# A change to a kernel

A Trainium2 kernel in raw Bass. Each change is traced through the code before it is run; then its result is given, and at the end why.

## The inputs

From the reference program:

~~~python
D_MODEL = 1024
BATCH = 1
SEQ = 256
DEPTH = 2
CHUNK = 64
N_META = 16
Q_BLOCK = 128
EPS = 1e-6
ROPE_THETA = 10000.0
RET_HEADS = 4
RET_QK_DIM = 128
RET_V_DIM = 128
RET_QK_W = RET_HEADS * RET_QK_DIM
RET_WIDTH = RET_HEADS * RET_V_DIM
MLA_HEADS = 4
MLA_NOPE = 128
MLA_ROPE = 64
MLA_V = 128
MLA_Q_RANK = 256
MLA_KV_RANK = 128
MLA_WIDTH = MLA_HEADS * MLA_V
MIX_WIDTH = RET_WIDTH + MLA_WIDTH
IN_SIZES = (RET_QK_W, RET_QK_W, RET_WIDTH, RET_WIDTH, MLA_Q_RANK, MLA_KV_RANK, MLA_ROPE)
D_IN = sum(IN_SIZES)
IN_SPLITS = tuple(int(s) for s in np.cumsum(IN_SIZES)[:-1])
D_FF = 3584
N_EXPERTS = 8
TOP_K = 2
N_DENSE = (DEPTH + 1) // 2
N_MOE = DEPTH // 2
kernel_name = "hybrid_retention_mla_moe_chunk_causal"
_drawn_inputs = setup_inputs
def setup_inputs(seed: int = 0) -> dict:
    key = jax.random.key(seed)
    ks = jax.random.split(key, 24)
    f32 = jnp.float32
    def nrm(k, shape, fan_in):
        return jax.random.normal(k, shape, f32) * (fan_in ** -0.5)
    def gain(k, shape):
        return 1.0 + 0.02 * jax.random.normal(k, shape, f32)
    return {
        "x": jax.random.normal(ks[0], (BATCH, SEQ, D_MODEL), f32),
        "meta_tokens": jax.random.normal(ks[1], (N_META, D_MODEL), f32),
        "attn_norm": gain(ks[2], (DEPTH, D_MODEL)),
        "w_in": nrm(ks[3], (DEPTH, D_MODEL, D_IN), D_MODEL),
        "q_norm": gain(ks[4], (DEPTH, MLA_Q_RANK)),
        "w_uq": nrm(ks[5], (DEPTH, MLA_Q_RANK, MLA_HEADS * (MLA_NOPE + MLA_ROPE)), MLA_Q_RANK),
        "kv_norm": gain(ks[6], (DEPTH, MLA_KV_RANK)),
        "w_ukv": nrm(ks[7], (DEPTH, MLA_KV_RANK, MLA_HEADS * (MLA_NOPE + MLA_V)), MLA_KV_RANK),
        "ret_out_gain": gain(ks[8], (DEPTH, RET_WIDTH)),
        "mla_out_gain": gain(ks[9], (DEPTH, MLA_WIDTH)),
        "w_out": nrm(ks[10], (DEPTH, MIX_WIDTH, D_MODEL), MIX_WIDTH),
        "ffn_norm": gain(ks[11], (DEPTH, D_MODEL)),
        "dense_w_gate": nrm(ks[12], (N_DENSE, D_MODEL, D_FF), D_MODEL),
        "dense_w_up": nrm(ks[13], (N_DENSE, D_MODEL, D_FF), D_MODEL),
        "dense_w_down": nrm(ks[14], (N_DENSE, D_FF, D_MODEL), D_FF),
        "router_w": nrm(ks[15], (N_MOE, D_MODEL, N_EXPERTS), D_MODEL),
        "moe_w_gate": nrm(ks[16], (N_MOE, N_EXPERTS, D_MODEL, D_FF), D_MODEL),
        "moe_w_up": nrm(ks[17], (N_MOE, N_EXPERTS, D_MODEL, D_FF), D_MODEL),
        "moe_w_down": nrm(ks[18], (N_MOE, N_EXPERTS, D_FF, D_MODEL), D_FF),
        "final_norm": gain(ks[19], (D_MODEL,)),
    }
def setup_inputs(seed=0):
    import zlib
    import numpy as np
    out = dict(_drawn_inputs(seed))
    spreads = {}
    factors = {'ret_out_gain': 4.641, 'final_norm': 8.163, 'q_norm': 3.572, 'ffn_norm': 3.396}
    for name, (base, spread) in spreads.items():
        noise = np.random.default_rng([zlib.crc32(name.encode()), seed]).standard_normal(out[name].shape)
        drawn = base * np.exp(spread * noise) if base else spread * noise
        out[name] = __import__('jax').numpy.asarray(drawn.astype(out[name].dtype))
    for name, factor in factors.items():
        out[name] = (out[name] * factor).astype(out[name].dtype)
    return out
~~~

## The kernel

This version passes the check below. Parts that the changes do not touch are left out, as marked.

~~~python
from contextlib import ExitStack
import numpy as np
import concourse.bass as bass
from concourse import mybir
F32 = mybir.dt.float32
F32R = mybir.dt.float32r
I32 = mybir.dt.int32
ALU = mybir.AluOpType
ACT = mybir.ActivationFunctionType
AX = mybir.AxisListType
P = 128
D = 1024
DK = D // P
META = 16
# ... lines 15 to 18 left out
HEADS = 4
QR, KVR = 256, 128
ROPE = 64
SCALE = (P + ROPE) ** -0.5
DFF = 3584
EXPERTS = 8
CAP = 96
TOK = 32
TILES_OF = CAP // TOK
SMALL = CAP - TOK
BIG = 1e30
SCRATCH = 13632
GAIN_AT = 10144
UNIT = 2048
SLOTS = 6
HSLOTS = 3
MOE_SLOTS = SLOTS + 2 * HSLOTS + 4
UQ_COLS, UKV_COLS = 1536, 1024
DECAY, MASK = 384, 416
T1_COLS, T2_COLS = HEADS * DECAY + MASK, L
ATTN_UNITS = 18
CHUNKS = DFF // 256
FFN_UNITS = 3 * CHUNKS
DENSE_AT = ATTN_UNITS
ATTN1_AT = ATTN_UNITS + FFN_UNITS
MOE_AT = 2 * ATTN_UNITS + FFN_UNITS
FF_GROUPS = 4
FQ = DFF // (4 * FF_GROUPS)
FF_TILES = 4 * FQ // P
EXPERT_UNITS = FF_GROUPS * (DK + (FF_TILES + 1) // 2)
N_UNITS = MOE_AT + EXPERTS * EXPERT_UNITS
ROUNDS = -(-FRAMES // CAP)
PASSES = ROUNDS * EXPERTS
SLOT_COLS = PASSES + 1
UP_BANKS = [(0, 1, 2), (3, 4, 0), (1, 2, 3), (4, 0, 1)]
DOWN_BANKS = (5, 6, 7)
U_UQ, U_UKV, U_RV, U_RG, U_T1, U_RG2, U_T2, U_WO = 6, 7, 8, 10, 11, 12, 13, 14
G_ATTN, G_FFN, G_RET, G_MLA, G_Q, G_KV, G_COLS = 0, 16, 32, 40, 48, 52, 54
C_COS, C_SIN, C_COS64, C_SIN64 = 0, L, 2 * L, 3 * L
C_ID = 4 * L
C_TRI, C_IOTA = C_ID + P, C_ID + 2 * P
C_LOW = C_IOTA + P
C_ROW = C_LOW + EXPERTS * EXPERTS
C_QUARTER = C_ROW + HEADS * P
# ... lines 63 to 69 stand in the diff
PROB_TILES = [(P, 0, META + P), (P, META + P, MASK), (META, MASK, MASK + META)]
SCORE_BANKS = [6, 7, 4, 5]
GROUPS = [(0, 4), (4, 6), (6, 7), (7, 8)]
ROPES = ["kpe", "q0", "q1", "q2", "q3", "k0", "k1", "k2", "k3", "qpe0", "qpe1"]
N_ROPES = len(ROPES)
DIRECT = (U_UQ, U_UKV, U_T1, U_T2)
def ffn_order():
    order = [("g", 0), ("u", 0)]
    for c in range(1, CHUNKS):
        order += [("g", c), ("u", c), ("d", c - 1)]
    return order + [("d", CHUNKS - 1)]
def moe_order():
    def up(g):
        return [("w", g, k) for k in range(DK)]
    def down(g):
        return [("d", g, i) for i in range((FF_TILES + 1) // 2)]
    return up(0) + up(1) + up(2) + up(3) + down(0) + down(1) + down(2) + down(3)
FFN_ORDER = ffn_order()
FFN_POS = {key: n for n, key in enumerate(FFN_ORDER)}
MOE_ORDER = moe_order()
MOE_POS = {key: m for m, key in enumerate(MOE_ORDER)}
def moe_cols(key):
    return 8 * FQ if key[0] == "w" else D * min(2, FF_TILES - 2 * key[2])
def is_direct(n):
    return (n - (ATTN1_AT if n >= ATTN1_AT else 0)) in DIRECT
PIECES = [(0, slice(j * 512, (j + 1) * 512), j, j == 3) for j in range(4)]
PIECES += [(1, slice(j * 1024, (j + 1) * 1024), 3, j == 1) for j in range(2)]
SPLIT_OF = {}
DIRECT_OF = {}
for _n in range(MOE_AT):
    _t = DIRECT_OF if is_direct(_n) else SPLIT_OF
    _t[_n] = len(_t)
MOE_SPLIT = len(SPLIT_OF)
UNIT_OF = {v: k for k, v in SPLIT_OF.items()}
def build(nc, stream, h0, gains, router_w, fnorm, consts, out):
    with ExitStack() as ctx:
        def sb(name, shape, dt=F32):
            return ctx.enter_context(nc.sbuf_tensor(name, shape, dt))
        def sem(name):
            return ctx.enter_context(nc.semaphore(name))
        ring_at = -(-nc.sbuf_base // 32) * 32
# ... lines 111 to 162 left out
        qT, kT, rg = carve3(HEADS, L), carve3(HEADS, L), carve3(HEADS, L)
        qn, kn = carve3(HEADS, L), carve3(HEADS, L)
        rv, vm = carve3(3, 512), carve3(3, 512)
        qpe, kpe, ckv, cq = carve3(2, L), carve(L), carve(L), carve3(2, L)
        raw = carve3(3, L)
        turned = rg[:, 0:3, :]
# ... lines 169 to 184 left out
        oh1, oh2 = carve3(2, EXPERTS), carve3(2, EXPERTS)
        v12 = carve3(2, 4)
        cnt, v_total = carve(4), carve(EXPERTS)
        fin = carve3(2, 4)
        res = carve3(2, D)
        dev_tok = carve3(2, 4)
        h_flat = hT[:, :, :].rearrange("p k t -> p (k t)")
        xt = h_flat[:, 0:TILES_OF * DK * TOK].rearrange("p (s c) -> p s c", s=TILES_OF)
        a_moe = h_flat[:, TILES_OF * DK * TOK:TILES_OF * (DK * TOK + FQ)].rearrange("p (s c) -> p s c", s=TILES_OF)
        ht_flat = carve(FF_GROUPS * TILES_OF * FQ + TOK)
        ht = ht_flat[:, 0:FF_GROUPS * TILES_OF * FQ].rearrange("p (b s c) -> p b s c", b=FF_GROUPS, s=TILES_OF)
        assert at[0] <= GAIN_AT
        gain_row = scratch[:, GAIN_AT:GAIN_AT + D]
        x_rows = scratch[:, GAIN_AT + D:GAIN_AT + D + TILES_OF * 256].rearrange("p (s c) -> p s c", s=TILES_OF)
        slot_up2 = scratch[:, GAIN_AT + 2 * D - 4:GAIN_AT + 2 * D].rearrange("p (t i) -> p t i", t=2)
        res_quarters = ht_flat[:, TILES_OF * FQ:TILES_OF * FQ + 2 * D].rearrange("p (t d) -> p t d", t=2)
        back = scratch[:, GAIN_AT:GAIN_AT + 2 * D].rearrange("p (t d) -> p t d", t=2)
        res_flat = res[:, :, :].rearrange("p t d -> p (t d)")
        into_tokens = res_flat[:, 0:TILES_OF * FRAMES].rearrange("p (s n) -> p s n", s=TILES_OF)
        y_last = res_flat[:, TILES_OF * FRAMES:TILES_OF * (FRAMES + 256)].rearrange("p (s n) -> p s n", s=TILES_OF)
        place = scratch[:, GAIN_AT + 2 * D:GAIN_AT + 2 * D + 2 * EXPERTS].rearrange("p (t e) -> p t e", t=2)
        placed = scratch[:, GAIN_AT + 2 * D + 16:GAIN_AT + 2 * D + 32].rearrange("p (t e) -> p t e", t=2)
        slot_f = scratch[:, GAIN_AT + 2 * D + 32:GAIN_AT + 2 * D + 36].rearrange("p (t i) -> p t i", t=2)
        slot_up = scratch[:, GAIN_AT + 2 * D + 36:GAIN_AT + 2 * D + 40].rearrange("p (t i) -> p t i", t=2)
        fn_sb = scratch[:, GAIN_AT + 2 * D + 40:GAIN_AT + 3 * D + 40]
        banks = ctx.enter_context(nc.psum_tensor("bank", [P, 8, 512], F32))
        bank = [banks[:, i, :] for i in range(8)]
        slot_in = [sem(f"slot_in{i}") for i in range(MOE_SLOTS)]
        direct_used, split_hi, split_lo, w_used = sem("direct_used"), sem("split_hi"), sem("split_lo"), sem("w_used")
        af_ready, mixf_ready, mix_hi = sem("af_ready"), sem("mixf_ready"), sem("mix_hi")
        first_in, first_hi, first_lo = [sem(f"first_in{i}") for i in range(4)], sem("first_hi"), sem("first_lo")
        half_summed = sem("half_summed")
        row_hi, row_ready, sq_summed, mla_read = sem("row_hi"), sem("row_ready"), sem("sq_summed"), sem("mla_read")
        eps_ready, mean_ready, mean_rooted = sem("eps_ready"), sem("mean_ready"), sem("mean_rooted")
        g_done, g_scaled, rg_scaled = sem("g_done"), sem("g_scaled"), sem("rg_scaled")
        a_hi_ready = sem("a_hi_ready")
        const_in, fn_in, out_stored = sem("const_in"), sem("fn_in"), sem("out_stored")
        x_in, gains_in, rw_in = [sem(f"x_in{q}") for q in range(4)], sem("gains_in"), sem("rw_in")
        gain_in, rw_ready, tok_sum, tok_std = sem("gain_in"), sem("rw_ready"), sem("tok_sum"), sem("tok_std")
        pack_ready, tok_square, gained_ready = sem("pack_ready"), sem("tok_square"), sem("gained_ready")
        ones_set, meta_zero = sem("ones_set"), sem("meta_zero")
# ... lines 226 to 232 stand in the diff
        silu_g, mix_ready, wo_done = sem("silu_g"), sem("mix_ready"), sem("wo_done")
        gu_done, silu_done, a_ready, d_done = sem("gu_done"), sem("silu_done"), sem("a_ready"), sem("d_done")
        link_sem = sem("vector_link")
        lg_done, sel_ready, pos_done = sem("lg_done"), sem("sel_ready"), sem("pos_done")
        gexp_in, gexp_out = sem("gexp_in"), sem("gexp_out")
        tok_done, tok_free = sem("tok_done"), sem("tok_free")
        rounds_ready, order_ready = sem("rounds_ready"), sem("order_ready")
        e_gu, e_silu, e_af, total_done = sem("e_gu"), sem("e_silu"), sem("e_af"), sem("total_done")
        ht_ready, y_done, y_free = sem("ht_ready"), sem("y_done"), sem("y_free")
        ye_ready, sc_out, acc_added = sem("ye_ready"), sem("sc_out"), sem("acc_added")
        g_ready, gt_done, xg_ready = sem("g_ready"), sem("gt_done"), sem("xg_ready")
        table_set, table_out, table_link, pair_set, slot_out, table_in = (
            sem("table_set"), sem("table_out"), sem("table_link"), sem("pair_set"), sem("slot_out"), sem("table_in"))
        ranked, gates_in = sem("ranked"), sem("gates_in")
        gates_ready, hn_out, rows_in, rows_set = sem("gates_ready"), sem("hn_out"), sem("rows_in"), sem("rows_set")
        acc_out, acc_in, back_zero, back_added = sem("acc_out"), sem("acc_in"), sem("back_zero"), sem("back_added")
        norm_set = sem("norm_set")
        fsq, fstd, res_ready = sem("final_squares"), sem("final_std"), sem("res_ready")
        fin_eps, fin_scale = sem("fin_eps"), sem("fin_scale")
        graded_ready, last_half = sem("graded_ready"), sem("last_half")
        y_tile, y_copied, y_moved, tokens_set = sem("y_tile"), sem("y_copied"), sem("y_moved"), sem("tokens_set")
        def col(c, n=P):
            return c_sb[:, c:c + n]
        ident, tri = col(C_ID), col(C_TRI)
        def gain(c):
            return g_sb[:, c:c + 1]
        def slot(unit):
            return ring[:, unit % SLOTS, :]
        def pair(i, half):
            return moe_ring[:, SLOTS + (MOE_SPLIT - HSLOTS + i) % HSLOTS + HSLOTS * half, :]
        def third(i):
            return parts_ring[:, 8 * L * i:8 * L * i + UNIT]
        moe_slots = [moe_ring[:, i, :] for i in range(SLOTS)]
        moe_slots += [third(1), pair(0, 0), pair(0, 1), pair(1, 0), pair(1, 1), third(2), pair(2, 0), pair(2, 1), third(0)]
        moe_slots += [sq[:, 0:UNIT]]
        def moe_unit(m):
            return moe_slots[m % MOE_SLOTS][:, 0:moe_cols(MOE_ORDER[m])]
        def moe_arrivals(m):
            return 16 * ((MOE_AT // SLOTS if m % MOE_SLOTS < SLOTS else 0) + m // MOE_SLOTS + 1)
        def arrived(eng, unit):
            eng.wait_ge(slot_in[unit % SLOTS], 16 * (unit // SLOTS + 1))
# ... lines 274 to 281 left out
        def o_(name, layer):
            return layer * N_OUTS + OUTS.index(name)
# ... lines 284 to 295 left out
        def _(sp):
# ... lines 297 to 316 left out
            def load_expert(it, e):
                for m, key in enumerate(MOE_ORDER):
# ... lines 319 to 324 left out
                    elif m == 6:
                        sp.wait_ge(out_done, o_("g3", 1) + 1)
                    elif m in (7, 8):
                        sp.wait_ge(w_used, MOE_SPLIT - 2)
                    elif m in (9, 10):
                        sp.wait_ge(w_used, MOE_SPLIT - 1)
                    elif m == 11:
                        sp.wait_ge(mla_read, 2)
                    elif m in (12, 13, 14):
                        sp.wait_ge(w_used, MOE_SPLIT)
                    elif m == 15:
# ... lines 336 to 479 left out
        def _(pe):
            used_up = []
            def release(i, inc, count=1):
                if inc is not None:
                    i.then_inc(inc, count)
                elif used_up:
# ... lines 486 to 489 left out
            def turn(dst, src, inc=None):
                n = src.shape[0]
                return release(nc.tensor.transpose(dst, src, ident[0:n, 0:n]), inc)
# ... lines 493 to 502 left out
            def attention(layer):
                u0 = base_of(layer)
                def rot_bank(name, cols=L):
                    o = o_(name, layer)
                    if o >= 4:
                        pe.wait_ge(out_free, o - 3)
                    return bank[o % 4][:, first_of(name, layer):cols]
                f0 = META if layer else 0
                def proj(name, unit, half):
                    dst = rot_bank(name)
                    c = slice(first_of(name, layer), L)
                    early = layer == 0 and unit == 1 and half == 0
                    if early:
                        pe.wait_ge(first_lo, 4)
                    parts_of = (w_hi[:, 1, :], w_lo[:, 1, :]) if early else split(pe, u0 + unit)
                    w = [x.rearrange("p (k c) -> p k c", k=DK)[:, :, half * P:(half + 1) * P] for x in parts_of]
                    for k in range(DK):
                        if early and k == DK // 2:
                            split(pe, u0 + unit)
                        mm3(dst, [x[:, k, :] for x in w], [x[:, c] for x in row(2 * layer, k)], k == 0, k == DK - 1,
                            out_done if k == DK - 1 else None)
                    if half:
                        used_up.append((w_used, 1))
                def proj_first(names):
                    dst = [rot_bank(name) for name in names]
                    if layer == 0:
                        w = [x[:, 0, :].rearrange("p (k c) -> p k c", k=DK) for x in (w_hi, w_lo)]
                    else:
                        w = [x.rearrange("p (k c) -> p k c", k=DK) for x in split(pe, u0)]
                    for k in range(DK):
                        if layer == 0 and k == DK - 2:
                            split(pe, u0)
                        elif layer == 0 and k % 2 == 0:
                            pe.wait_ge(first_lo, k // 2 + 1)
                        pe.wait_ge(row_ready, 2 * layer * DK + k + 1)
                        for half in range(2):
                            mm3(dst[half], [x[:, k, half * P:(half + 1) * P] for x in w], row(2 * layer, k),
                                k == 0, k == DK - 1, out_done if k == DK - 1 else None)
                    used_up.append((w_used, 1))
                def ones_sum(name, srcs):
                    dst = rot_bank(name)
                    for i, x in enumerate(srcs):
                        mm(dst, ones, x, i == 0, i == len(srcs) - 1, out_done if i == len(srcs) - 1 else None)
# ... lines 546 to 552 stand in the diff
                    for k in range(2):
                        mm(dst, w[:, k, tile * P:(tile + 1) * P], cq[:, k, f0:L], k == 0, k == 1, out_done if k else None)
                def value_rows(src, t):
                    p0 = TILES[t][0]
                    return src[:, p0:p0 + P]
                def tok_rows(src, t):
                    p0, n = TILES[t]
                    return src[:, p0:p0 + n]
                def latent_scores():
                    pe.wait_ge(rope_done, N_ROPES * (layer + 1))
                    pe.wait_ge(out_free, o_("kn3", layer) + 1)
                    parts_of = [(0, META + P), (META + P, L), (MASK, META)][0:2 if layer else 3]
                    for t, (c0, n) in enumerate(parts_of):
                        for h in range(HEADS):
                            d = bank[SCORE_BANKS[h]][0:TILES[t][1], c0:c0 + n]
                            release(nc.tensor.matmul(d, tok_rows(qn[:, h, :], t), kn[:, h, 0:n], start=t == 0, stop=False,
                                                     skip_group_check=True), None)
                    for t, (c0, n) in enumerate(parts_of):
                        for h in range(HEADS):
                            d = bank[SCORE_BANKS[h]][0:TILES[t][1], c0:c0 + n]
                            x = slice(64 * (h % 2), 64 * (h % 2) + 64)
                            release(nc.tensor.matmul(d, tok_rows(qpe[x, h // 2, :], t), kpe[x, 0:n], start=False, stop=True,
                                                     skip_group_check=True), sc_done if t == len(parts_of) - 1 else None)
                def pair(u):
                    if u < 2:
                        pe.wait_ge(sc_free, HEADS * (layer + 1))
                    elif u < 6:
                        pe.wait_ge(pt_free, HEADS * layer + u - 1)
                    else:
                        pe.wait_ge(decayed, HEADS * layer + u - 5)
                    return bank[4 + 2 * (u % 2)], bank[5 + 2 * (u % 2)]
                def prob_transposes(h):
                    x, y = pair(h)
                    pe.wait_ge(p2_ready, HEADS * layer + h + 1)
                    p = p_of(h)
                    a, b, m = p[:, 0:META + P], p[:, META + P:MASK], p[:, MASK:MASK + P]
                    turn(x[:, 0:P], a[:, META:META + P])
                    turn(x[:, P:2 * P], b[:, META:META + P])
                    turn(x[:, 2 * P:3 * P], b[:, META + P:L])
                    if layer == 0:
                        turn(y[:, 0:P], m)
                    turn(y[:, META:META + P], a[:, 0:P])
                    turn(y[:, META + P:L], b[:, 0:P], pt_done)
                def retention_scores(h):
                    x, y = pair(HEADS + h)
                    mm(x[:, 0:2 * P], kT[:, h, META:META + P], qT[:, h, META:L], True, True)
                    mm(x[:, 2 * P:3 * P], kT[:, h, META + P:L], qT[:, h, META + P:L], True, True, rs_done if h else None)
                    if h == 0:
                        for i in range(HEADS):
                            mm(y[32 * i:32 * i + 32, f0:L], kT[:, i, 0:32], qT[:, i, f0:L], True, True,
                               rs_done if i == HEADS - 1 else None)
                def weigh(name, u, vals):
                    h = u % HEADS
                    dst = rot_bank(name)
                    if u < HEADS:
                        pe.wait_ge(pt_free, HEADS * layer + h + 1)
                    else:
                        pe.wait_ge(decayed, HEADS * layer + h + 1)
                    if u == 0:
                        pe.wait_ge(out_free, o_("rv2", layer) + 1)
                    if u == 2 * HEADS - 1:
                        used_up.append((direct_used, 2))
                    c = slice(h * P, (h + 1) * P)
                    b = u % 2
                    mm(dst, vals[:, 2, c], STy[:, b, f0:L], True, False)
                    mm(dst[:, META - f0:], vals[:, 0, c], STx[:, b, 0:2 * P], False, False)
                    mm(dst[:, META + P - f0:], vals[:, 1, c], STx[:, b, 2 * P:3 * P], False, True, out_done)
                def pack_sum(name, odd):
                    dst = rot_bank(name)
                    pe.wait_ge(out_free, o_("yR3" if odd else "yM3", layer) + 1)
                    for h in range(HEADS):
                        mm(dst[32 * h:32 * h + 32, :], ones[:, 0:32], sq3[:, 2 * h + odd, f0:L], True, True,
                           out_done if h == HEADS - 1 else None)
                def spread(name):
                    odd, h = name[1] == "R", int(name[2])
                    dst = rot_bank(name)
                    pe.wait_ge(pack_ready, 2 * layer + odd + 1)
                    q = slice(32 * h, 32 * h + 32)
                    mm(dst, col(C_ROW + h * P)[q, :], sq3[q, 2 * odd, f0:L], True, True, out_done)
                proj_first(("ckv", "kpe"))
                proj("cq0", 1, 0)
                proj("cq1", 1, 1)
                square_sum(2 * layer)
                proj("q0", 2, 0)
                proj("q1", 2, 1)
                pe.wait_ge(out_free, o_("cq1", layer) + 1)
                ones_sum("sckv", [sq3[:, 0, :]])
# ... lines 640 to 646 stand in the diff
                w = slot(u0 + U_UKV)
                for h in range(HEADS):
                    mm(rot_bank(f"kn{h}"), w[:, h * P:(h + 1) * P], ckv, True, True, out_done)
                for t in range(3):
                    mm(rot_bank(f"v{t}", 512), value_rows(ckv, t), w[:, 512:1024], True, True, out_done)
                used_up.append((direct_used, 1))
                pe.wait_ge(const_in, 16)
                latent_scores()
                for h in range(HEADS):
                    proj(f"rT{h}", U_RV + h // 2, h % 2)
                prob_transposes(0)
                for t in range(3):
                    dst = rot_bank(f"rv{t}", 512)
                    pe.wait_ge(out_free, o_("rT3", layer) + 1)
                    for h in range(HEADS):
                        turn(dst[:, h * P:(h + 1) * P], value_rows(std[:, h, :], t), out_done if h == HEADS - 1 else None)
                proj("g0", U_RG, 0)
                prob_transposes(1)
                weigh("yM0", 0, vm)
                proj("g1", U_RG, 1)
                prob_transposes(2)
                weigh("yM1", 1, vm)
                proj("g2", U_RG2, 0)
                prob_transposes(3)
                weigh("yM2", 2, vm)
                retention_scores(0)
                weigh("yM3", 3, vm)
                retention_scores(1)
                weigh("yR0", 4, rv)
                pack_sum("sM", 0)
                retention_scores(2)
                weigh("yR1", 5, rv)
                retention_scores(3)
                weigh("yR2", 6, rv)
                spread("bM0")
                spread("bM1")
                spread("bM2")
                spread("bM3")
                weigh("yR3", 7, rv)
                proj("g3", U_RG2, 1)
                pack_sum("sR", 1)
                def wo(d, heads, last):
                    w = [x.rearrange("p (k c) -> p k c", k=DK)[:, :, (d % 2) * P:(d % 2 + 1) * P]
                         for x in split(pe, u0 + U_WO + d // 2)]
                    for k in heads:
                        if d == 0 and k < HEADS:
                            pe.wait_ge(mix_ready, 6 * layer + 3 + k)
                        elif d == 0 and k in (4, 6):
# ... lines 695 to 700 left out
                p0 = f0
# ... lines 702 to 708 left out
                pe.wait_ge(out_free, (layer + 1) * N_OUTS)
# ... lines 710 to 802 left out
            def expert(it, last=False, tiles=range(TILES_OF), first=False):
# ... lines 804 to 809 left out
                def up(g):
# ... lines 811 to 814 left out
                    for k in range(DK):
                        w = arrival(("w", g, k)).rearrange("p (q c) -> p q c", q=4)
                        for s in tiles:
                            if k == 0 and TILES_OF * g + s >= 5:
                                pe.wait_ge(e_af, it * (FF_GROUPS * TILES_OF) + TILES_OF * g + s - 4)
                            for q in range(4):
# ... lines 821 to 823 left out
                                elif q == 3 and k == DK - 1:
# ... lines 825 to 832 left out
                def down(g):
                    for f in range(FF_TILES):
                        w = arrival(("d", g, f // 2)).rearrange("p (f n) -> p f n", n=D)
                        for s in tiles:
# ... lines 837 to 843 left out
                            elif g == FF_GROUPS - 1 and f == FF_TILES - 1:
# ... lines 845 to 894 left out
        def _(act):
            A = nc.scalar.activation
            def high(n):
# ... lines 898 to 900 left out
                A(w_hi[:, n % HSLOTS, :], slot(UNIT_OF[n]), ACT.Copy).then_inc(split_hi, 1)
            def high_piece(piece):
                u, c, i, end = piece
                act.wait_ge(slot_in[u] if end else first_in[i], 16)
                A(w_hi[:, u, c], ring[:, u, c], ACT.Copy).then_inc(split_hi if end else first_hi, 1)
            def row_high(n, k):
                if n:
                    act.wait_ge(h_added, [0, 0, 8 + DK * (CHUNKS - 1)][n] + k + 1)
                elif k % 2 == 0:
# ... lines 910 to 912 left out
                A(row(n, k)[0], hT[:, k, :], ACT.Copy, scale=row_gain(n, k)).then_inc(row_hi, 1)
# ... lines 914 to 918 left out
            def rows(n, late=(), mid=()):
                for k in range(DK):
# ... lines 921 to 928 left out
                    elif k == 6:
# ... lines 930 to 933 left out
            def attention(layer):
                def src(name, rows=P, cols=L):
                    o = o_(name, layer)
                    act.wait_ge(out_done, o + 1)
                    return bank[o % 4][0:rows, first_of(name, layer):cols]
                f0 = META if layer else 0
                b = SPLIT_OF[base_of(layer)]
                def keep(name, dst, rows=P, cols=L):
                    A(dst[:, first_of(name, layer):], src(name, rows, cols), ACT.Copy).then_inc(out_free, 1)
                def keep_square(name, dst, sq_dst):
                    s = src(name)
                    A(dst[:, first_of(name, layer):], s, ACT.Copy)
                    A(sq_dst[:, first_of(name, layer):], s, ACT.Square).then_inc(out_free, 1)
                def mean(name, dst, n):
                    A(dst, src(name), ACT.Copy, scale=1.0 / n).then_inc(out_free, 1)
                def root(name, dst, n):
                    A(dst[:, first_of(name, layer):], src(name), ACT.Sqrt, bias=eps_sb[:, 0:1], scale=1.0 / n).then_inc(out_free, 1)
                def keep_raw(name):
                    r = ROPES.index(name)
                    if r >= 3:
                        act.wait_ge(rope_done, layer * N_ROPES + r - 2)
                    s = src(name)
                    half = ROPE // 2 if "pe" in name else P // 2
                    c = slice(first_of(name, layer), L)
                    A(raw[:, r % 3, c], s, ACT.Copy)
                    for p in range(0, P, 2 * half):
                        A(turned[p:p + half, r % 3, c], s[p + half:p + 2 * half, :], ACT.Copy)
                        x = A(turned[p + half:p + 2 * half, r % 3, c], s[p:p + half, :], ACT.Copy)
                    x.then_inc(out_free, 1)
                def exps(h):
                    act.wait_ge(p1_ready, HEADS * layer + h + 1)
                    p = p_of(h)
                    for t, (rows, c0, c1) in enumerate(PROB_TILES[0:2 if layer else 3]):
                        x = A(p[0:rows, c0:c1], p[0:rows, c0:c1], ACT.Exp, bias=nmx[0:rows, h, t:t + 1], scale=SCALE,
                              accum_out=sums[0:rows, h, t:t + 1])
                    x.then_inc(exp_done, 1)
                def tables(h):
                    act.wait_ge(pt_done, HEADS * layer + h + 1)
                    x, y = bank[4 + 2 * (h % 2)], bank[5 + 2 * (h % 2)]
                    A(STx[:, h % 2, :], x[:, 0:3 * P], ACT.Copy)
                    A(STy[0:META, h % 2, f0:L], y[0:META, f0:L], ACT.Copy).then_inc(pt_free, 1)
                act.wait_ge(sq_summed, 2 * layer + 1)
                if layer:
                    act.wait_ge(acc_out, 16)
                keep_square("ckv", ckv, sq3[:, 0, :])
                high(b + 3)
                keep_raw("kpe")
                row_root(2 * layer)
                act.wait_ge(std_ready, 2 * layer + 1)
                A(std[:, 2, :], std[:, 3, :], ACT.Square, scale=EPS ** 0.5).then_inc(eps_ready, 1)
                keep_square("cq0", cq[:, 0, :], sq3[:, 1, :])
                keep_square("cq1", cq[:, 1, :], sq3[:, 2, :])
                high(b + 4)
                keep_raw("q0")
                keep_raw("q1")
                mean("sckv", std[:, 0, :], KVR)
                mean("scq", std[:, 1, :], QR)
                high(b + 5)
                for name in ROPES[3:9]:
                    keep_raw(name)
                    if name == "q2":
                        act.wait_ge(mean_ready, layer + 1)
# ... lines 996 to 1002 stand in the diff
                        keep_raw(name)
                for h in range(HEADS):
                    keep(f"kn{h}", kn[:, h, :])
                for t in range(3):
                    keep(f"v{t}", vm[:, t, :], P, 512)
                high(b + 7)
                high(b + 8)
                exps(0)
# ... lines 1011 to 1026 stand in the diff
                            tables(1)
                        elif h < 3:
                            tables(h + 1)
                    elif name[:2] == "yM":
                        keep_square(name, qn[:, h, :], sq3[:, 2 * h, :])
                    elif name[:2] == "yR":
                        keep_square(name, qT[:, h, :], sq3[:, 2 * h + 1, :])
                    elif name[0] == "b":
                        keep(name, std[:, h, :])
                    else:
                        root(name, sq3[:, 2 * (name == "sR"), :], P)
                    if name == "yM0":
                        high(b + 10)
                    elif name == "yM1":
                        high(b + 11)
                    elif name == "bM3":
                        for half in range(2):
                            act.wait_ge(mixf_ready, 6 * layer + half + 1)
                            x = slice(2 * half, 2 * half + 2)
                            A(mla_parts[layer][0][:, x, f0:L], qn[:, x, f0:L], ACT.Copy).then_inc(mix_hi, 1)
                    elif name == "sR":
                        high(b + 12)
                        act.wait_ge(rg_scaled, 2 * layer + 2)
                        A(rg[:, :, f0:L], rg[:, :, f0:L], ACT.Silu).then_inc(silu_g, 1)
                for h in range(HEADS):
                    act.wait_ge(mixf_ready, 6 * layer + 3 + h)
                    A(ret_parts[layer][0][:, h, f0:L], qT[:, h, f0:L], ACT.Copy).then_inc(mix_hi, 1)
            def dense():
                for m, (kind, c) in enumerate(FFN_ORDER):
                    n = SPLIT_OF[DENSE_AT] + m + HSLOTS
                    if kind == "u":
                        act.wait_ge(af_ready, c + 1)
                        A(ad_hi[c % 2], a_dense, ACT.Copy).then_inc(a_hi_ready, 1)
                    if m < FFN_UNITS - 1:
                        high(n)
                    if kind == "g":
                        act.wait_ge(g_scaled, c + 1)
                        A(sil_dense, sil_dense, ACT.Silu).then_inc(silu_done, 1)
            def turn_copies():
                def copy(n):
                    part, t = n // 2, n % 2
                    act.wait_ge(tok_done, n + 1)
                    A(acc[:, t, part * 512:(part + 1) * 512], bank[4 * part + t][:, :], ACT.Copy).then_inc(tok_free, 1)
                def square(n):
                    part, t = n // 2, n % 2
                    act.wait_ge(tok_done, n + 1)
                    A(sq[:, n * 512:(n + 1) * 512], bank[4 * part + t][:, :], ACT.Square,
# ... lines 1074 to 1085 left out
            def take_first(half):
                act.wait_ge(gt_done, half + 1)
                A(xt[:, :, half * P:(half + 1) * P].rearrange("p s (b t) -> p s b t", b=4),
                  bank[7 - half][:, 0:4 * CAP].rearrange("p (b s t) -> p s b t", b=4, s=TILES_OF), ACT.Copy).then_inc(xg_ready, 1 + half)
            def expert(it, final=False):
                A(norm_now[:, :], slot_norm[:, it, :], ACT.Copy).then_inc(norm_set, 1)
# ... lines 1092 to 1105 left out
                for s in range(TILES_OF):
# ... lines 1107 to 1110 left out
                    A(ye[:, s, :], bank[DOWN_BANKS[s]][:, 0:256], ACT.Copy, scale=slot_gate[:, it, s:s + 1]).then_inc(ye_ready, 1)
                A(warm[:, :], eps_sb[:, :], ACT.Copy).then_inc(y_free, 1)
# ... lines 1113 to 1150 left out
            for s in (0, 2):
                act.wait_ge(y_tile, s + 1)
                A(y_last[:, s, :], bank[DOWN_BANKS[s]][:, 0:256], ACT.Copy).then_inc(y_copied, 1)
# ... lines 1154 to 1167 left out
            A(res[:, 1, 512:D], graded, ACT.Copy, scale=fin[:, 1, 3:4]).then_inc(last_half, 1)
# ... lines 1169 to 1171 left out
        def _(dve):
# ... lines 1173 to 1208 left out
            def attention(layer):
                u0 = base_of(layer)
                b = SPLIT_OF[u0]
                f0 = META if layer else 0
                def rope(r):
# ... lines 1214 to 1216 left out
                    elif name.startswith("qpe"):
# ... lines 1218 to 1223 left out
                    dve.wait_ge(out_free, o_(name, layer) + 1)
# ... lines 1225 to 1236 left out
                def latent_norm():
                    dve.wait_ge(mean_rooted, layer + 1)
                    link(V.reciprocal(std[:, 0:2, :], std[:, 0:2, :]))
                    for x, g, s in [(ckv, G_KV + layer, 0), (cq[:, 0, :], G_Q + 2 * layer, 1), (cq[:, 1, :], G_Q + 2 * layer + 1, 1)]:
                        V.scalar_tensor_tensor(out=x, in0=x, scalar=gain(g), in1=std[:, s, :],
                                               op0=ALU.mult, op1=ALU.mult).then_inc(c_ready, 1)
# ... lines 1243 to 1262 left out
                def decay(h):
# ... lines 1264 to 1267 left out
                    m = slice(32 * h, 32 * h + META)
                    V.tensor_tensor(STy[0:META, s, f0:L], bank[5][m, f0:L], t2[m, f0:L], ALU.mult).then_inc(decayed, 1)
                def rest_latent(half):
                    dve.wait_ge(mix_hi, 6 * layer + half + 1)
                    x = slice(2 * half, 2 * half + 2)
                    high_part, dst = [y[:, x, f0:L] for y in mla_parts[layer]]
                    V.tensor_tensor(dst, qn[:, x, f0:L], high_part.bitcast(F32), ALU.subtract).then_inc(mix_ready, 1)
                def rest(h):
                    dve.wait_ge(mix_hi, 6 * layer + h + 3)
                    high_part, dst = [x[:, h, f0:L] for x in ret_parts[layer]]
                    V.tensor_tensor(dst, qT[:, h, f0:L], high_part.bitcast(F32), ALU.subtract).then_inc(mix_ready, 1)
                low(b + 3)
                dve.wait_ge(const_in, 16)
                row_scale(2 * layer)
                V.tensor_tensor(cos_r[:, :], col(C_COS, L), r_row[:, :], ALU.mult)
                link(V.tensor_tensor(sin_r[:, :], col(C_SIN, L), r_row[:, :], ALU.mult))
                rope(0)
                low(b + 4)
                rope(1)
                rope(2)
                dve.wait_ge(eps_ready, layer + 1)
                dve.wait_ge(out_free, o_("scq", layer) + 1)
                V.tensor_tensor(std[:, 0:2, :], std[:, 0:2, :], std[:, 2:3, :].to_broadcast([P, 2, L]), ALU.add).then_inc(mean_ready, 1)
                low(b + 5)
                latent_norm()
                rope(3)
                rope(4)
                V.tensor_tensor(cos_r[:, :], cos_r[:, :], r_row[:, :], ALU.mult)
                link(V.tensor_tensor(sin_r[:, :], sin_r[:, :], r_row[:, :], ALU.mult))
                rope(5)
                rope(6)
                rope(7)
                for r in range(8, N_ROPES):
                    rope(r)
                low(b + 6)
                dve.wait_ge(ones_set, 4)
                arrived(dve, u0 + U_T1)
                for h in range(HEADS - 1):
                    mask_max(h)
                    if h < 2:
                        low(b + 7 + h)
                normalise(0)
# ... lines 1310 to 1315 stand in the diff
                arrived(dve, u0 + U_T2)
                decay(0)
                decay(1)
                decay(2)
                dve.wait_ge(out_free, o_("sM", layer) + 1)
                V.reciprocal(sq3[:, 0, f0:L], sq3[:, 0, f0:L]).then_inc(pack_ready, 1)
                decay(3)
                dve.wait_ge(out_free, o_("g2", layer) + 1)
                V.tensor_tensor(rg[:, 0:3, f0:L], rg[:, 0:3, f0:L], r_row[:, f0:L].unsqueeze(1).to_broadcast([P, 3, L - f0]),
                                ALU.mult).then_inc(rg_scaled, 1)
                for h in range(HEADS):
                    m = qn[:, h, f0:L]
                    dve.wait_ge(out_free, o_(f"bM{h}", layer) + 1)
                    x = V.scalar_tensor_tensor(out=m, in0=m, scalar=gain(G_MLA + 4 * layer + h), in1=std[:, h, f0:L],
                                               op0=ALU.mult, op1=ALU.mult)
                    if h % 2:
                        x.then_inc(mixf_ready, 1)
                rest_latent(0)
                rest_latent(1)
                dve.wait_ge(out_free, o_("g3", layer) + 1)
                V.tensor_tensor(rg[:, 3, f0:L], rg[:, 3, f0:L], r_row[:, f0:L], ALU.mult).then_inc(rg_scaled, 1)
                dve.wait_ge(out_free, o_("sR", layer) + 1)
                V.reciprocal(sq3[:, 2, f0:L], sq3[:, 2, f0:L]).then_inc(pack_ready, 1)
                low(b + 12)
                dve.wait_ge(silu_g, layer + 1)
                for h in range(HEADS):
                    m = qT[:, h, f0:L]
                    x = V.scalar_tensor_tensor(out=m, in0=m, scalar=gain(G_RET + 4 * layer + h), in1=rg[:, h, f0:L],
                                               op0=ALU.mult, op1=ALU.mult)
                link(x)
                for h in range(HEADS):
                    dve.wait_ge(out_free, o_(f"bR{h}", layer) + 1)
                    V.tensor_tensor(qT[:, h, f0:L], qT[:, h, f0:L], std[:, h, f0:L], ALU.mult).then_inc(mixf_ready, 1)
                    if h:
                        rest(h - 1)
                rest(HEADS - 1)
                p0 = f0
                for d in range(DK):
                    if layer == 0 and d == 6:
                        row_low(1, 3)
                        row_low(1, 4)
# ... lines 1357 to 1360 left out
                    elif layer == 0 and d == 6:
# ... lines 1362 to 1593 left out
def kernel(**inputs):
# ... lines 1595 to 1603 left out
    for layer in range(2):
        at = 0 if layer == 0 else ATTN1_AT
        rq, rk, rv, rg, cq, ckv, kr = _np.split(x["w_in"][layer], [512, 1024, 1536, 2048, 2304, 2432], axis=1)
        units[at] = cols(_np.concatenate([ckv, kr, kr], axis=1))
        units[at + 1] = cols(cq)
        for i in range(2):
            units[at + 2 + i] = cols(rq[:, 256 * i:256 * (i + 1)])
            units[at + 4 + i] = cols(rk[:, 256 * i:256 * (i + 1)])
            units[at + U_RV + i] = cols(rv[:, 256 * i:256 * (i + 1)])
            units[at + (U_RG, U_RG2)[i]] = cols(rg[:, 256 * i:256 * (i + 1)])
# ... lines 1614 to 1653 left out
~~~

## The check

Each version is built for the chip and then run in the instruction-level simulator with its race detector on. The run must end, and the outputs must be finite and agree with the reference within bounds. A version can fail by a data race, a semaphore race, a deadlock, NaN or inf, wrong values, a read of memory that it has not written, or a refusal by the build. The simulator fills memory that was never written with NaN and refuses most reads of bytes that still belong to an earlier tile.

## Change 1, to the kernel above

~~~diff
--- before.py
+++ after.py
@@ -63,7 +63,7 @@
 C_COLS = C_QUARTER + 1
 TILES = [(META, P), (META + P, P), (0, META)]
 OUTS = (["ckv", "kpe", "cq0", "cq1", "q0", "q1", "sckv", "scq", "q2", "q3", "k0", "k1", "k2", "k3",
-         "qn0", "qn1", "qpe0", "qn2", "qpe1", "qn3", "kn0", "kn1", "kn2", "kn3", "v0", "v1", "v2",
+         "qpe0", "qpe1", "qn0", "qn1", "qn2", "qn3", "kn0", "kn1", "kn2", "kn3", "v0", "v1", "v2",
          "rT0", "rT1", "rT2", "rT3", "rv0", "rv1", "rv2", "g0", "yM0", "g1", "yM1", "g2", "yM2", "yM3", "yR0", "sM", "yR1", "yR2", "bM0", "bM1", "bM2", "bM3",
          "yR3", "g3", "sR", "bR0", "bR1", "bR2", "bR3"])
 N_OUTS = len(OUTS)
@@ -226,7 +226,7 @@
         sq_ready, ms_done, std_ready, h_added = sem("sq_ready"), sem("ms_done"), sem("std_ready"), sem("h_added")
         out_done, out_free = sem("out_done"), sem("out_free")
         rot_ready, rope_done = sem("rot_ready"), sem("rope_done")
-        c_ready = sem("c_ready")
+        c_ready, rv_kept = sem("c_ready"), sem("rv_kept")
         sc_done, sc_free, p1_ready, exp_done, p2_ready = (
             sem("sc_done"), sem("sc_free"), sem("p1_ready"), sem("exp_done"), sem("p2_ready"))
         pt_done, pt_free, rs_done, decayed = sem("pt_done"), sem("pt_free"), sem("rs_done"), sem("decayed")
@@ -546,7 +546,7 @@
                 def up_q(name):
                     tile = int(name[-1]) + (2 if name[1] == "n" else 0)
                     dst = rot_bank(name)
-                    if name == "qn0":
+                    if name == "qpe0":
                         arrived(pe, u0 + U_UQ)
                         pe.wait_ge(c_ready, 3 * layer + 3)
                     w = slot(u0 + U_UQ)[:, 0:UQ_COLS].rearrange("p (k c) -> p k c", k=2)
@@ -640,7 +640,7 @@
                 ones_sum("scq", [sq3[:, 1, :], sq3[:, 2, :]])
                 for r, name in enumerate(ROPES[3:9], start=2):
                     proj(name, 2 + r // 2, r % 2)
-                for name in OUTS[OUTS.index("qn0"):OUTS.index("kn0")]:
+                for name in OUTS[OUTS.index("qpe0"):OUTS.index("kn0")]:
                     up_q(name)
                 used_up.append((direct_used, 1))
                 arrived(pe, u0 + U_UKV)
@@ -996,7 +996,7 @@
                         A(std[:, 0:2, :], std[:, 0:2, :], ACT.Sqrt).then_inc(mean_rooted, 1)
                     if name == "q3":
                         high(b + 6)
-                for name in OUTS[OUTS.index("qn0"):OUTS.index("kn0")]:
+                for name in OUTS[OUTS.index("qpe0"):OUTS.index("kn0")]:
                     if name[1] == "n":
                         keep(name, qn[:, int(name[-1]), :])
                     else:
@@ -1011,16 +1011,17 @@
                 exps(1)
                 for h in range(HEADS):
                     keep(f"rT{h}", std[:, h, :])
-                    if h in (1, 2):
-                        exps(1 + h)
+                    if h in (1, 3):
+                        exps(2 + h // 2)
                 act.wait_ge(meta_zero, 1)
-                for t in range(3):
-                    keep(f"rv{t}", rv[:, t, :], P, 512)
                 A(warm[:, :], eps_sb[:, :], ACT.Sqrt)
                 high(b + 9)
                 for name in OUTS[OUTS.index("g0"):]:
                     h = int(name[-1]) if name[-1].isdigit() else 0
-                    if name[0] == "g":
+                    if name == "g0":
+                        act.wait_ge(rv_kept, 3 * layer + 3)
+                        A(rg[:, h, f0:], src(name), ACT.Copy).then_inc(out_free, 4)
+                    elif name[0] == "g":
                         keep(name, rg[:, h, :])
                         if h == 0:
                             tables(0)
@@ -1310,6 +1311,10 @@
                 mask_max(HEADS - 1)
                 for h in range(1, HEADS):
                     normalise(h)
+                for t in range(3):
+                    o = o_(f"rv{t}", layer)
+                    dve.wait_ge(out_done, o + 1)
+                    V.tensor_copy(rv[:, t, :], bank[o % 4][:, :]).then_inc(rv_kept, 1)
                 low(b + 9)
                 low(b + 10)
                 low(b + 11)
~~~

### Trace

1. The hunks in order:
 - `OUTS`: `qpe0, qpe1` move ahead of `qn0..qn3`. The length is unchanged; the indices of six names shift, and so do their banks `o % 4`.
 - A new semaphore, `rv_kept`.
 - `up_q`: the arrival and `c_ready` waits move from `qn0` to `qpe0`.
 - The PE and ACT loops over these names now start at `qpe0`.
 - ACT: `exps(2)` stays after `rT1`, and `exps(3)` moves from after `rT2` to after `rT3`. The three `rv` keeps go. `g0` gets its own branch with a wait on `rv_kept` and `out_free` +4, and the old `g` branch becomes an `elif`.
 - DVE: after the normalises it copies three PSUM banks into `rv` and increments `rv_kept`.

2. Indices in the new `OUTS`: `ckv` 0, `k3` 13, `qpe0` 14, `qpe1` 15, `qn0..qn3` 16 to 19, `kn0` 20 to `kn3` 23, `v0..v2` 24 to 26, `rT0..rT3` 27 to 30, `rv0..rv2` 31 to 33, `g0` 34, `yM0` 35, `g1` 36, `yM1` 37, `g2` 38. The total is 56 per layer.

3. Does the reorder break the first use of `cq` or of the weights? The first name is now `qpe0`, and `if name == "qpe0":` carries `arrived(pe, u0 + U_UQ)` and the wait `c_ready >= 3 * layer + 3`. The tile rule `int(name[-1]) + (2 if name[1] == "n" else 0)` goes by name, giving 0 and 1 for `qpe`, 2 to 5 for `qn`, as before. The ACT loop runs over the same slice as PE, so `out_done` and `out_free` keep one order. This closes.

4. Does `keep_raw("qpe0")` wait for something that now comes later? It is r = 9 and waits for `rope_done` at 11*layer + 7, meaning rope(6), which is `k1`. That rope needs `out_free` for index 11, issued by ACT before `qpe0`. `qpe1` (r = 10) needs rope(7), which is `k2`, index 12. Both are behind ACT in its own order, and `latent_norm()` precedes rope(3) on DVE. No cycle here.

5. Does moving `exps(3)` block anything? It waits for `p1_ready` 4, fed by `mask_max(3)`, which DVE issues after `normalise(0)`; `normalise(0)` has `exps(0)` behind it, issued much earlier. The bodies of `mask_max` and `normalise` are left out, but the calls keep their order on DVE. ACT needs `rT3` from PE first. PE's `proj("rT3", ...)` needs `out_free` >= 27, the freeing of `v2`, which is index 26, and does not need any exponent. The order holds.

6. The `rv` copies, layer 0. PE fills `rv0` in bank 31 % 4 = 3, `rv1` in bank 0, `rv2` in bank 1. Each is complete at `out_done` 32, 33, 34, and DVE waits `out_done >= o + 1` before reading `bank[o % 4]`. All 512 columns are written by the four `turn` calls. The operand types are legal: VectorE may read PSUM and write SBUF, as the Trainium skill's PSUM page lists.
 Could PE overwrite a bank before DVE reads it? Bank 3 is next used by `yM0` (35), which needs `out_free >= 32`. With the keeps removed, `out_free` stands at 31 after `rT3`, and only `g0`'s `.then_inc(out_free, 4)` moves it to 35, after `act.wait_ge(rv_kept, 3)`. So the banks are held until all three copies finish.

7. Can `g0` itself start? Index 34 needs `out_free >= 31`, met by `rT3`. Its bank is 2, formerly `rT3`'s. Its weights are unit 10; skipping the direct units 6 and 7, this is split b + 8, whose low part comes from `low(b + 7 + h)` at h = 1, ahead of the copies. So `low(b + 9)` sitting after the copies does not hold `g0`. The increment of 4 covers three `rv` outputs plus `g0` itself, so the later count agrees with 56 per layer.
 `weigh` reads `rv` only from `yR0` on; its `u == 0` wait, `out_free >= 34`, is met by the jump to 35, which follows the copies. ACT's `meta_zero` wait is kept, but its setter is left out, and so is whether DVE needs it before writing `rv`; no conclusion is drawn there.

8. The control flow of the `g` branch. Before the change:
 `if name[0] == "g":` / `keep(name, rg[:, h, :])` / `if h == 0:` / `tables(0)` / `tables(1)` / `elif h < 3:` / `tables(h + 1)`.
 The inner `if` is nested inside the `g` branch. After the change the chain is `if name == "g0":` (wait, copy, increment), then `elif name[0] == "g":` with the keep and the inner `if`. Is `h == 0` still reachable there? Only `g0` has that digit among the `g` names, and it is taken by the first branch. So `tables(0)` and `tables(1)` are never called. `g1` calls `tables(2)`, `g2` calls `tables(3)`, `g3` calls none.

9. Who waits for those calls? `tables(h)` ends in `.then_inc(pt_free, 1)`. It is the only printed source of `pt_free`, and four calls per layer were exactly what PE's thresholds `HEADS * layer + h + 1` count, which leaves no room for an unseen second source in the passing code.
 PE after `rv`: `proj("g0", ...)`, `prob_transposes(1)`, then `weigh("yM0", 0, vm)`. Inside, `rot_bank` passes once `g0` is freed, then `pe.wait_ge(pt_free, HEADS * layer + h + 1)` asks for 1 in layer 0. `pt_free` is 0.

10. Could ACT reach `tables(2)` and supply that 1? After `g0` the next name on ACT is `yM0`, whose `keep_square` calls `src`, which waits `out_done >= 36`. Only PE's last matmul in `weigh("yM0", ...)` raises it from 35 to 36. `g1`, with `tables(2)`, comes behind `yM0` on ACT, and `tables(2)` would also need `pt_done` 3, from a `prob_transposes(2)` that PE issues after `yM0`. So PE waits for ACT and ACT waits for PE, on every schedule.

11. Does something else fail before that point? `STx` and `STy` are not read, since PE stops before its matmuls. DVE can go on to `decay(0)`, but PE's `retention_scores(0)` comes after `weigh("yM2", ...)`, so no decay input appears. The `rv` path up to `g0` is ordered per steps 6 and 7. The only loose point is the unseen `meta_zero` setter.

12. Weighing: the reorder, the `exps` move and the `rv` hand-off to DVE hold in the printed lines. The `g0` branch drops `tables(0)` and `tables(1)`, leaving `pt_free` at 0 against a wait for 1, in layer 0 and independent of timing. The forecast is a hang: PE at `weigh("yM0", ...)` and ACT at `src("yM0")` waiting on each other.

Verdict before the run: it deadlocks (chance of passing: 2 in 100).

### Result

The version deadlocked.

~~~text
DeadlockException: Deadlock detected!
simulate(): machine quiescent with 10 timeline(s) still parked — deadlock:
  Core 0: ACT waits for PE, PE waits for ACT.
  The program has branches, so an instruction said to be still to come may never run.
  Core 0: ACT is stuck at I-12968 (Activation, kernel.py:945): out_done (Sem163) is 35 and must be >= 36. PE I-2837 (Matmult, kernel.py:489) would add 1, but comes 3 instructions after I-2834, where PE is stuck; 76 more instructions would add to it.
  Core 0: PE is stuck at I-2834 (EventSemaphore, just before kernel.py:489): pt_free (Sem175) is 0 and must be >= 1. ACT I-12977 (Activation, kernel.py:974) would add 1, but comes 6 instructions after I-12968, where ACT is stuck; 3 more instructions would add to it.
  Core 0: DVE is stuck at I-14041 (TensorTensor, kernel.py:1186): split_hi (Sem117) is 10 and must be >= 11. ACT I-12972 (Activation, kernel.py:901) would add 1, but comes 3 instructions after I-12968, where ACT is stuck; 59 more instructions would add to it.
  Core 0: PL is stuck at I-1625 (Memset, kernel.py:379): a_ready (Sem183) is 0 and must be >= 1. DVE I-14165 (TensorTensor, kernel.py:1409) would add 1, but comes 69 ins
~~~

## Trying a fix

Steps 8 to 10 found it: PE at pt_free 0 of 1, ACT at out_done 35 of 36, because g0 skips tables(0) and tables(1). DVE at split_hi 10 of 11 is secondary: high(b + 10) follows yM0. The message is cut after PL. The repair returns both calls to g0's branch.

~~~diff
--- before.py
+++ after.py
@@ -1022,10 +1022,9 @@
                         act.wait_ge(rv_kept, 3 * layer + 3)
                         A(rg[:, h, f0:], src(name), ACT.Copy).then_inc(out_free, 4)
+                        tables(0)
+                        tables(1)
                     elif name[0] == "g":
                         keep(name, rg[:, h, :])
-                        if h == 0:
-                            tables(0)
-                            tables(1)
-                        elif h < 3:
+                        if h < 3:
                             tables(h + 1)
                     elif name[:2] == "yM":
~~~

The four pt_free increments per layer return, in the old order. tables(1) needs prob_transposes(1), which PE issues after proj("g0") and before the wait of yM0, so no new cycle appears. The rv copies finish before out_free jumps by 4. What the hang hid is the later part, from `yM0` on, layer 1 included. The risks there look small. Chance of passing: 88 in 100.

The patched version passed the check.

The pass confirms that the two calls in the `g0` branch end the hang. It cures the fault: the `pt_free` increments are back, and the reorder, the moved `exps` and the `rv` copies on DVE stay. It gives up nothing and leaves no like place in the printed lines. That DVE's wait for `split_hi` stands in `low(b + 10)` rests on the left-out body of `low`, so it is likely. The patched version was not run on a chip.

## Why change 1 failed

The rule comes from the code: a wait can pass only if its increment is issued without first needing that wait. Before the change `g0` went through the general `g` branch, where `h == 0` issued both table calls before ACT moved on to `yM0`. The Trainium skill's page on debugging hangs names an unsatisfiable set of semaphore waits as a cause of hangs, so a chip would hang too (not run).

The trace in hindsight. The trace's forecast was right. Steps 8 to 10 decided it, and they hold.

Step 11 is false in "DVE can go on to `decay(0)`". The calls `low(b + 9)`, `low(b + 10)` and `low(b + 11)` stand before `decay(0)`, and the message has DVE stuck on `split_hi`, which fits `low(b + 10)` (likely, since the body of `low` is left out). DVE never reaches `decay(0)` in the failing version.

Step 1 is false in "the indices of six names shift": `qn3` is at 19 in both lists and keeps its bank, so five names shift. The forecast does not rest on it.

Steps 5 and 7 touch left-out lines, the bodies of `mask_max` and `normalise` and the `meta_zero` setter. The patched version keeps the reorder, the moved `exps` and the `rv` copies, so the check accepts them together.

To carry over. When one name is split off into its own branch ahead of an `elif`, list every call nested in the old branch, check that each is still reachable, and recount the semaphore increments those calls supplied against every wait on those semaphores.
